# A change to a kernel

A Trainium2 kernel in raw Bass. Each change is traced through the code before it is run; then its result is given, and at the end why.

## The inputs

From the reference program:

~~~python
D_MODEL = 1024
BATCH = 1
SEQ = 256
DEPTH = 1
DEC_BATCH = 1
DEC_SEQ = 1024
PAST_LEN = 128
D_MIX = D_MODEL
CONV_W = D_MIX // 2
CONV_K = 3
N_HEADS = 4
V_DIM = (D_MIX // 2) // N_HEADS
QK_DIM = V_DIM // 2
QK_W = N_HEADS * QK_DIM
V_W = N_HEADS * V_DIM
N_GATES = 4
CHUNK = 128
N_EXPERTS = 16
EXPERT_FF = 1024
CAPACITY_FACTOR = 2
EPS = 1e-6
SPLITS = (CONV_W, 2 * CONV_W, 3 * CONV_W,
          3 * CONV_W + QK_W, 3 * CONV_W + 2 * QK_W,
          3 * CONV_W + 2 * QK_W + V_W, 3 * CONV_W + 2 * QK_W + 2 * V_W)
D_IN = 3 * CONV_W + 2 * QK_W + 2 * V_W + N_GATES * N_HEADS
kernel_name = "hybrid_conv_mlstm_ec_moe_encoder"
_drawn_inputs = setup_inputs
def setup_inputs(seed: int = 0) -> dict:
    key = jax.random.key(seed)
    ks = jax.random.split(key, 16)
    f32 = jnp.float32
    x_prompt = jax.random.normal(ks[0], (BATCH, SEQ, D_MODEL), f32)
    x_sample = jax.random.normal(ks[1], (DEC_BATCH, DEC_SEQ, D_MODEL), f32)
    norm1_g = 1.0 + 0.05 * jax.random.normal(ks[2], (DEPTH, D_MODEL), f32)
    w_in = jax.random.normal(ks[3], (DEPTH, D_MODEL, D_IN), f32) * D_MODEL ** -0.5
    conv_w = jax.random.normal(ks[4], (DEPTH, CONV_K, CONV_W), f32) * CONV_K ** -0.5
    i_bias = 0.1 * jax.random.normal(ks[5], (DEPTH, 2, N_HEADS), f32)
    f_bias = jnp.linspace(3.0, 6.0, N_HEADS, dtype=f32)[None, None, :] + \
        0.1 * jax.random.normal(ks[6], (DEPTH, 2, N_HEADS), f32)
    gate_bias = jnp.stack([i_bias[:, 0], f_bias[:, 0], i_bias[:, 1], f_bias[:, 1]], axis=1)
    head_norm_g = 1.0 + 0.05 * jax.random.normal(ks[7], (DEPTH, V_W), f32)
    w_out = jax.random.normal(ks[8], (DEPTH, D_MIX, D_MODEL), f32) * D_MIX ** -0.5
    norm2_g = 1.0 + 0.05 * jax.random.normal(ks[9], (DEPTH, D_MODEL), f32)
    w_router = jax.random.normal(ks[10], (DEPTH, D_MODEL, N_EXPERTS), f32) * D_MODEL ** -0.5
    w_gate = jax.random.normal(ks[11], (DEPTH, N_EXPERTS, D_MODEL, EXPERT_FF), f32) * D_MODEL ** -0.5
    w_up = jax.random.normal(ks[12], (DEPTH, N_EXPERTS, D_MODEL, EXPERT_FF), f32) * D_MODEL ** -0.5
    w_down = jax.random.normal(ks[13], (DEPTH, N_EXPERTS, EXPERT_FF, D_MODEL), f32) * EXPERT_FF ** -0.5
    final_g = 1.0 + 0.05 * jax.random.normal(ks[14], (D_MODEL,), f32)
    return {"x_prompt": x_prompt, "x_sample": x_sample, "norm1_g": norm1_g, "w_in": w_in,
            "conv_w": conv_w, "gate_bias": gate_bias, "head_norm_g": head_norm_g, "w_out": w_out,
            "norm2_g": norm2_g, "w_router": w_router, "w_gate": w_gate, "w_up": w_up,
            "w_down": w_down, "final_g": final_g}
def setup_inputs(seed=0):
    import zlib
    import numpy as np
    out = dict(_drawn_inputs(seed))
    spreads = {}
    factors = {'head_norm_g': 2.889, 'norm2_g': 3.206}
    for name, (base, spread) in spreads.items():
        noise = np.random.default_rng([zlib.crc32(name.encode()), seed]).standard_normal(out[name].shape)
        drawn = base * np.exp(spread * noise) if base else spread * noise
        out[name] = __import__('jax').numpy.asarray(drawn.astype(out[name].dtype))
    for name, factor in factors.items():
        out[name] = (out[name] * factor).astype(out[name].dtype)
    return out
~~~

## The kernel

This version passes the check below. Parts that the changes do not touch are left out, as marked.

~~~python
from contextlib import ExitStack
import concourse.bass as bass
from concourse import mybir
ALU = mybir.AluOpType
ACT = mybir.ActivationFunctionType
AX_X = mybir.AxisListType.X
F32 = mybir.dt.float32
F32R = mybir.dt.float32r
BF16 = mybir.dt.bfloat16
U32 = mybir.dt.uint32
P = 128
NEG = -1.0e30
# ... lines 13 to 19 left out
def hybrid_conv_mlstm_moe(nc, x_prompt, x_sample, norm1_g, w_in, conv_w, gate_bias, head_norm_g, w_out,
                          norm2_g, w_router, w_gate, w_up, w_down, final_g, y_prompt, y_sample):
    D = x_prompt.shape[2]
    SP_, SS_ = x_prompt.shape[1], x_sample.shape[1]
    T = SP_ + SS_
    KD = D // P
    NT = T // P
    NTP = SP_ // P
    CW = conv_w.shape[2]
    H = gate_bias.shape[2]
    DV = (D // 2) // H
    DK = DV // 2
    QK = H * DK
    VW = H * DV
    NE = w_gate.shape[1]
    FF = w_gate.shape[3]
    KF = FF // P
    CAPP, CAPS = 2 * SP_ // NE, 2 * SS_ // NE
    NC = CAPP + CAPS
    EPS = 1e-6
# ... lines 40 to 42 left out
    ROWS = 36
# ... lines 44 to 59 left out
    BATCHES = [(0, 2), (2, 6), (6, NT)]
# ... lines 61 to 74 left out
    for j, (kind, _, part) in enumerate(chunks):
# ... lines 76 to 107 left out
    with out:
# ... lines 109 to 112 left out
        psum = out.enter_context(nc.psum_tensor("psum", [P, 8, 512], F32))
        ident = keep("ident", [P, P])
        colS = keep("colS", [P, 36, 40])
        zrow = keep("zrow", [ROWS, 1])
        aff = keep("aff", [P, NT, NE])
# ... lines 118 to 140 left out
        KEPT = [("gbias", [P, 1], F32), ("cw", [P, 3, CW // P], F32), ("g1c", [P, KD], F32), ("mst", [ROWS, NT], F32),
                ("st1", [P, 4, NT], F32), ("eps1", [P, 1], F32)]
# ... lines 143 to 153 left out
        def narrow(kind, k, t0, w):
            off = kind * SP_ + t0 if t0 < SP_ else 2 * SP_ + kind * (T - SP_) + t0 - SP_
            return b["hn_nar"][:, k, off:off + w]
        LOW, HIGH, EVERY = 0, 1, slice(0, KD)
# ... lines 158 to 164 left out
        assert T - SP_ == D
# ... lines 166 to 176 left out
        d.update(overlay(at_weights + 5 * SLOT, ("xs", [P, 2, D], F32)))
        d.update(overlay(at_stage, ("x1", [P, 2, D], F32)))
        d.update(overlay(at_conv, ("tk", [P, 2, D], F32), ("g2b", [P, D], F32)))
        scan_small = [("negm", [P, 2, 2 * H, P], F32), ("SD", [P, 2 * H, P], F32), ("hgc", [P, H], F32),
                      ("g2c", [P, KD], F32), ("wr", [P, KD, NE], F32), ("sm", [P, 2, 16], F32),
                      ("ms", [P, 2, 3, H + 1], F32), ("nlm", [P, 2], F32)]
# ... lines 183 to 186 left out
        assert size(scan_small) <= size(GATES) and size(scan_in) <= size(STATES) and size(scan_work) <= size(TAPS)
        d.update(overlay(at_gates, *scan_small))
        d.update(overlay(at_states, *scan_in))
        d.update(overlay(at_taps, *scan_work))
        d.update(overlay(size(HN[:1]), ("router", [P, KD, T], F32)))
# ... lines 192 to 197 stand in the diff
        og = d["og"][:, 2, SP_:T].rearrange("p (s n) -> p s n", s=2)
        g2b = d["g2b"][:, :]
        def out_raw(k):
            return d["woraw0"][:, k, :] if k < 4 else d["woraw4"][:, k, SP_:T]
        def out_hi(k):
            if k < 4:
                return d[("woh0", "woh2")[k // 2]][:, k % 2, :]
            return d["woh4"][:, k, SP_:T]
        def out_lo(k):
            return d["wol0"][:, k, :] if k < 4 else d["wol4"][:, k, SP_:T]
        HALF2, PROMPT = 32, 64
        SEL = PROMPT + NE
        AFF = keep("AFF", [SEL, SS_ // 2])
        GV = keep("GV", [SEL, P])
        GI = keep("GI", [SEL, P], U32)
        GIF = keep("GIF", [SEL, P])
# ... lines 214 to 221 left out
        f = stage_buffers([
# ... lines 223 to 226 left out
            ("hc", [P, KF, 2, CAPS], F32R), ("hbf", [P, KF, CAPS], BF16),
# ... lines 228 to 240 left out
        FINAL_BATCHES = [(0, 4), (4, NT)]
# ... lines 242 to 245 left out
        S = {n: sem("s_" + n) for n in (
            "bar act_ch dve_ch pool_ch "
            "x_in0 x_in1 x_in2 g1_in g1_small const zeroed small_in sumsq rooted xn_done xT_ps hn_hi hn_lo hn_nar "
# ... lines 249 to 251 left out
            "ld0 ld1 ldm0 ldm1 ld_mix0 ld_mix1 ld_x0 ld_x1 padded qs_done s_ps e_exp e_done sd_done num_ps router "
            "den_done hb_done ht_done hsum mix_done mixT_ps mxh_done mxl_done o_ps x1_done "
# ... lines 254 to 262 left out
        ld_mix, ld_x = (S["ld_mix0"], S["ld_mix1"]), (S["ld_x0"], S["ld_x1"])
        wo_in, st_out = (S["wo_in0"], S["wo_in4"], S["wo_in5"], S["wo_in6"], S["wo_in7"]), (S["st_out0"], S["st_out1"])
        x1_out, tk_out = (S["x1_out0"], S["x1_out1"]), (S["tk_out0"], S["tk_out1"])
# ... lines 266 to 282 left out
        ORDER = list(range(NTP, NT)) + list(range(NTP))
        NS = NT - NTP
# ... lines 285 to 289 left out
        def joint(m):
            return m >= NS
        LATE = NS - 1
# ... lines 293 to 314 left out
        def _(sp):
# ... lines 316 to 398 left out
            def load_x(n):
                if n >= 2:
                    sp.wait_ge(S["x1_done"], 2 * (n - 1))
                sp.dma_start(d["xs"][:, n % 2, :], x_chunk[ORDER[n]]).then_inc(ld_x[n % 2], 16)
# ... lines 403 to 434 left out
            def load_weights(e, s, first=False):
                for j in range(NB):
                    if first and j == 0:
                        sp.wait_ge(S["o_ps"], 2 * NT)
# ... lines 439 to 476 left out
            sp.wait_ge(S["f_out"], 16 * NS)
        @block.gpsimd
        def _(pool):
# ... lines 480 to 483 left out
            pool.memset(b["eps1"][:, :], EPS).then_inc(S["const"], 1)
# ... lines 485 to 497 left out
            def store_group(i):
                _, kind, part, m, t0, w = pgroups[i]
# ... lines 500 to 511 left out
                if i == of_chunk[2][-1]:
                    pool.wait_ge(S["rows_nat"], 1)
                    pool.wait_ge(S["rows_exp"], 9)
                    with nc.allow_non_contiguous_dma(reason="one decay a chunk"):
                        for dr in range(2):
# ... lines 517 to 519 left out
                            last = (P - 1, 0)[dr]
# ... lines 521 to 544 left out
            def late_tokens(m):
                if m == LATE:
                    pool.wait_ge(S["g2b_in"], 16)
                else:
                    pool.wait_ge(S["aff_done"], NT)
                pool.wait_ge(S["tk_scaled"], m - LATE + 1)
                pool.tensor_tensor(d["tk"][:, m % 2, :], d["tk"][:, m % 2, :], g2b, ALU.mult
                                   ).then_inc(S["tk_done"], 1)
                pool.wait_ge(S["tk_done"], m + 1)
# ... lines 554 to 580 left out
            for n in range(NT + 2):
                if n >= 2:
                    m = n - 2
                    t = tokens_of(m)
                    pool.wait_ge(S["x1_done"], 2 * (m + 1))
                    pool.dma_start(acc_d[t, :], d["x1"][:, m % 2, :]).then_inc(x1_out[m % 2], 16)
# ... lines 587 to 592 left out
                elif n >= 2 and m < LATE:
                    pool.wait_ge(S["tk_done"], m + 1)
# ... lines 595 to 597 left out
            for s in range(2):
                pool.wait_ge(x1_out[s], 16 * (NT // 2))
# ... lines 600 to 618 left out
            def scatter(e):
                pool.wait_ge(S["y_done"], e + 1)
                settle()
                pool.indirect_dma_start(acc_d, bass.IndirectOffsetOnAxis(ap=f["idx"][:, 1, 0:1], axis=0),
                                        f["yt"][:, :], None, compute_op=ALU.add).then_inc(S["scat"], 16)
                pool.indirect_dma_start(acc_quarters, bass.IndirectOffsetOnAxis(ap=f["idx"][:, 1, 1:2], axis=0),
                                        f["yp"][:, :], None, compute_op=ALU.add).then_inc(S["scat"], 16)
# ... lines 626 to 629 left out
            def expert(e, first=False, last=False):
# ... lines 631 to 645 left out
                pool.wait_ge(S["idx_cp"], 1 + 3 * e + (2 if last else 3))
# ... lines 647 to 673 left out
            pool.wait_ge(S["f_out"], 16 * NS)
# ... lines 675 to 680 left out
        def _(act):
            ch = Chain(act, S["act_ch"])
            def tokens_high(n):
                act.wait_ge(S["xT_ps"], n + 1)
                act.activation(b["hn_hi"][:, :, n * P:(n + 1) * P], psum[:, 2 * (n % 2):2 * (n % 2) + 2, :]
                               .rearrange("p a (k t) -> p (a k) t", k=4), ACT.Copy).then_inc(S["hn_hi"], 1)
            def token_sums(i, lo, hi):
                act.wait_ge(x_in[i], 16 * (BATCHES[i][1] - BATCHES[i][0]))
# ... lines 689 to 693 left out
            def root(i):
                lo, hi = BATCHES[i]
                act.wait_ge(S["sumsq"], hi)
                act.activation(b["st1"][:, 1, lo:hi], b["st1"][:, 0, lo:hi], ACT.Sqrt, bias=b["eps1"][:, 0:1]
                               ).then_inc(S["rooted"], 1)
# ... lines 699 to 780 left out
            for i in range(9, len(pgroups)):
# ... lines 782 to 787 left out
                if i == of_chunk[-1][-1]:
# ... lines 789 to 792 left out
                    act.activation(b["TM"][r, :], b["TM"][r, :], ACT.Ln, bias=1.0).then_inc(S["soft"], 1)
# ... lines 794 to 796 left out
                if i in EXPS_AT:
# ... lines 798 to 801 left out
                    act.activation(b["R"][0:H, q, :], src[0:H, :], ACT.Exp, scale=scale).then_inc(S["rows_exp"], 1)
                    for lo, hi in seqs:
                        act.activation(reverse(b["R"][32:32 + H, q, :], lo, hi), natural(src[32:32 + H, :], lo, hi),
                                       ACT.Exp, scale=scale).then_inc(S["rows_exp"], 1)
                if i == of_chunk[3][2]:
                    for k in range(3):
                        act.wait_ge(S["colT_ps"], k + 1)
                        n = min(12, 3 * NT - 12 * k)
                        act.activation(colS[:, 12 * k:12 * k + n, 0:ROWS],
                                       psum[:, k, 0:480].rearrange("p (a c) -> p a c", c=40)[:, 0:n, 0:ROWS], ACT.Copy
                                       ).then_inc(S["col_done"], 1)
            def exponentials(n):
# ... lines 814 to 818 left out
                for r in range(2 * H):
                    dr, h = r // H, r % H
                    i = act.activation(d["E"][:, n % 2, r, :], d["negm"][:, n % 2, r, :], ACT.Exp,
                                       bias=colS[:, colslot(ORDER[n], 0), 32 * dr + h:32 * dr + h + 1])
                i.then_inc(S["e_exp"], 1)
            def out_high(k):
# ... lines 825 to 830 left out
                act.activation(out_hi(k), out_raw(k), ACT.Copy, scale=d["hgc"][:, k - 4:k - 3] if k >= 4 else 1.0
                               ).then_inc(S["wo_hi"], 1)
            def conv_high(n):
                act.wait_ge(ld_mix[n % 2], 16 * 2 * (n // 2 + 1))
                if n >= 2:
                    act.wait_ge(S["o_ps"], 2 * (n - 1))
                act.activation(mxh[:, n % 2, 0:4, :], cvs[:, n % 2, :, :], ACT.Copy).then_inc(S["mxh_done"], 1)
            def heads_high(n):
                act.wait_ge(S["mixT_ps"], n + 1)
                act.activation(mxh[:, n % 2, 4:8, :], psum[:, 5, :].rearrange("p (k t) -> p k t", k=4),
                               ACT.Copy).then_inc(S["mxh_done"], 1)
            def columns_out(m, h):
                act.wait_ge(S["xT_ps2"], 2 * m + h + 1)
                if h == 0 and m >= 1:
                    act.wait_ge(S["lg_part"], m)
                act.activation(d["xT"][:, 4 * h:4 * h + 4, :], psum[:, 6 + h, :].rearrange("p (k t) -> p k t", k=4),
                               ACT.Copy).then_inc(S["xT_done"], 1)
            def logit_parts(m):
                act.wait_ge(S["lg_part"], m + 1)
                if m >= 1:
                    act.wait_ge(S["lg_ps"], m)
                act.activation(quarter_sums, psum[:, logit_bank(m), SP_:SP_ + P], ACT.Copy).then_inc(S["part_done"], 1)
            def token_squares(m):
                act.wait_ge(S["x1_done"], 2 * (m + 1))
                if m >= 1:
                    act.wait_ge(S["sum2"], m)
                act.activation(d["junk"][:, :], d["x1"][:, m % 2, :], ACT.Square, scale=D ** -0.5,
                               accum_out=d["ms"][:, m % 2, 0, H:H + 1]).then_inc(S["sum2"], 1)
            def scaled_tokens(m):
                act.wait_ge(tk_out[m % 2], 16 * (m // 2))
                if not joint(m):
                    act.wait_ge(S["lgmax"], m + 1)
                act.activation(d["tk"][:, m % 2, :], d["x1"][:, m % 2, :], ACT.Copy, scale=d["ms"][:, m % 2, 1, H:H + 1]
                               ).then_inc(S["tk_scaled"], 1)
            def softmax_terms(m):
                act.wait_ge(S["lgmax"], m + 1)
# ... lines 867 to 885 stand in the diff
                        act.wait_ge(S["ht_done"], n)
                    for h in range(H):
                        i = act.activation(d["hb"][:, h, :], psum[:, 3 + h % 2, VPAD * (h // 2):VPAD * (h // 2) + DV],
                                           ACT.Copy, scale=d["sm"][:, n % 2, 4 + by_half(h):5 + by_half(h)])
# ... lines 890 to 892 left out
                    if n >= 2:
                        logit_parts(n - 2)
                    act.wait_ge(S["ht_done"], n + 1)
                    if n >= 1:
                        act.wait_ge(S["hsum"], n)
                    for h in range(H):
                        i = act.activation(d["junkh"][:, h, :], d["ht"][:, h, :], ACT.Square, scale=DV ** -0.5,
                                           accum_out=d["ms"][:, n % 2, 0, h:h + 1])
                    i.then_inc(S["hsum"], 1)
                    if n == 0:
# ... lines 903 to 927 stand in the diff
                if j >= RING:
                    act.wait_ge(S["gu_ps"], 8 * e + 2 * ((j - RING) // 2) + 2)
                elif not first and j < 2:
                    act.wait_ge(S["gu_ps"], 8 * e)
                elif not first:
                    act.wait_ge(S["dn_ps"], 4 * e + j - 5)
                act.activation(f["ehi"][:, j % RING, :], f["eraw"][:, raw_slot(s, j), :], ACT.Copy
                               ).then_inc(S["ehi"], 1)
            def narrow_tokens(e, s):
                act.wait_ge(S["xc_hi"], 3 * e + 3)
                act.activation(f["xb"][:, s, :, :], xc[s][:, :, 0, :].bitcast(F32), ACT.Copy
                               ).then_inc(S["xb_done"], 1)
            def tokens_high(e, s, g, bank):
                act.wait_ge(S["exT_ps"], 3 * e + g + 1)
                act.activation(token_slots(xc[s][:, :, 0, :], g), token_psum(bank, g), ACT.Copy
                               ).then_inc(S["xc_hi"], 1)
            def y_out(e):
                act.wait_ge(S["dn_ps"], 4 * e + 4)
                act.wait_ge(S["idx_cp"], 1 + 3 * e + 3)
                for h in range(2):
                    act.activation(f["yt"][:, 512 * h:512 * h + 512], psum[:, 4 + h, :], ACT.Copy,
                                   scale=f["gcol"][:, 0:1])
                act.activation(f["yp"][:, :], psum[:, 6, 0:CH], ACT.Copy, scale=f["gcol"][:, 1:2]
                               ).then_inc(S["y_done"], 1)
            def final_sums(k0, k1):
                for k in range(k0, k1):
# ... lines 954 to 963 left out
            def expert(e, s, h3, first=False, last=False):
                def ahead(j):
                    if not last:
# ... lines 967 to 970 left out
                for p in range(4):
# ... lines 972 to 979 left out
                    act.activation(f["hc"][:, 2 * p:2 * p + 2, 0, :], f["hid"][:, 2 * p:2 * p + 2, 0:CAPS], ACT.Copy
                                   ).then_inc(S["hc_hi"], 1)
                    act.activation(f["hbf"][:, 2 * p:2 * p + 2, :], f["hid"][:, 2 * p:2 * p + 2, 0:CAPS], ACT.Copy
# ... lines 983 to 1003 left out
            k0, k1 = FINAL_BATCHES[1]
            act.wait_ge(S["f_sum"], k1)
            act.activation(fs[:, 1, k0:k1], fs[:, 0, k0:k1], ACT.Sqrt, bias=eps).then_inc(S["f_root"], 1)
# ... lines 1007 to 1013 left out
            act.activation(fl[:, 1, 1:2], psum[:, 7, 0:1], ACT.Sqrt, bias=eps).then_inc(S["f_root"], 1)
            act.wait_ge(S["f_sq"], 2)
            act.activation(fl[:, 1, 0:1], fl[:, 0, 0:1], ACT.Sqrt, bias=eps).then_inc(S["f_root"], 1)
        @block.vector
        def _(dve):
            ch = Chain(dve, S["dve_ch"])
            def inverse_root(r, v, t):
                ch(dve.tensor_scalar(v, v, EPS, None, ALU.add))
                ch(dve.tensor_scalar(r.bitcast(U32), v.bitcast(U32), -0.5, float(0x5f3759df), ALU.mult, ALU.add))
                c = 1.0
                for _ in range(3):
                    ch(dve.tensor_tensor(t, r, r, ALU.mult))
                    ch(dve.tensor_tensor(t, t, v, ALU.mult))
                    ch(dve.scalar_tensor_tensor(r, t, -3.0 * c * c, r, ALU.add, ALU.mult))
                    c = -2.0 * c ** 3
                ch(dve.tensor_scalar(r, r, 1.0 / c, None, ALU.mult))
            def polish(r, v, t):
                ch(dve.reciprocal(r, r))
                ch(dve.tensor_tensor(t, r, r, ALU.mult))
                ch(dve.scalar_tensor_tensor(t, t, -0.5, v, ALU.mult, ALU.mult))
                ch(dve.scalar_tensor_tensor(r, t, 1.5, r, ALU.add, ALU.mult))
# ... lines 1035 to 1040 left out
            def token_roots(i):
# ... lines 1042 to 1044 left out
                dve.wait_ge(S["rooted"], i + 1)
# ... lines 1046 to 1084 left out
            def gate_rows():
# ... lines 1086 to 1097 left out
                for c in range(NT):
                    t = slice(c * P, (c + 1) * P)
                    i = dve.tensor_tensor_scan(b["LF"][:, t], b["LF"][:, t], zero, 0.0, ALU.add, ALU.add)
# ... lines 1101 to 1103 left out
                for c in range(NT):
                    t = slice(c * P, (c + 1) * P)
                    if c in starts:
                        ch(dve.memset(b["mst"][:, c:c + 1], 0.0))
                    else:
                        ch(dve.tensor_tensor(b["mst"][:, c:c + 1], last_col(b["MM"], c - 1),
                                             last_col(b["LF"], c - 1), ALU.add))
                    ch(dve.tensor_tensor_scan(b["MM"][:, t], b["LI"][:, t], zero, b["mst"][:, c:c + 1],
                                              ALU.max, ALU.add))
# ... lines 1113 to 1125 left out
                dve.tensor_tensor(b["LF"][:, :], b["LF"][:, :], b["MM"][:, :], ALU.add).then_inc(S["rows_t"], 1)
# ... lines 1127 to 1140 left out
            def update_states(i):
                dve.wait_ge(S["u_ps"], i + 1)
                if True:
                    if i >= 1:
                        dve.wait_ge(st_out[(i - 1) % 2], 32 * ((i - 1) // 2 + 1))
                    for dr, c in ((0, fwd[i]), (1, bwd[i])):
                        for pr in range(2):
# ... lines 1148 to 1150 left out
                            else:
                                k = dve.scalar_tensor_tensor(new, b["ST"][:, i % 2, dr, pr, 0:VA],
                                                             b["dcb"][:, dr, pr, c:c + 1],
                                                             psum[:, 1 + dr, VPAD * pr:VPAD * pr + VA],
                                                             ALU.mult, ALU.add)
# ... lines 1156 to 1161 stand in the diff
                    ch(dve.max(best, AFF[rows, 0:width]))
                    ch(dve.max_index(GI[rows, 8 * r:8 * r + 8], best, AFF[rows, 0:width]))
                    if (r + 1) * 8 < count:
                        ch(dve.match_replace(AFF[rows, 0:width], best, AFF[rows, 0:width], -2.0))
            def residual(n, h):
                dve.wait_ge(S["o_ps"], 2 * n + h + 1)
                if h == 0:
                    dve.wait_ge(ld_x[n % 2], 16 * (n // 2 + 1))
                    if n >= 2:
                        dve.wait_ge(x1_out[n % 2], 16 * (n // 2))
                        if n - 2 < LATE:
                            dve.wait_ge(S["tk_done"], n - 1)
                        else:
                            dve.wait_ge(S["tk_scaled"], 1)
# ... lines 1176 to 1178 left out
                dve.tensor_tensor(d["x1"][:, n % 2, 512 * h:512 * h + 512], psum[:, 6 + h, :],
                                  d["xs"][:, n % 2, 512 * h:512 * h + 512], ALU.add).then_inc(S["x1_done"], 1)
# ... lines 1181 to 1194 left out
            def router_weights():
                dve.wait_ge(S["cst_in"], 16 * 3)
                dve.memset(router[:, :, NE:QUARTERS], 0.0)
                dve.tensor_tensor(router[:, :, 0:NE], d["wr"][:, :, :], d["g2c"][:, :].rearrange("p (k a) -> p k a", a=1)
                                  .to_broadcast([P, KD, NE]), ALU.mult)
                ch(dve.tensor_tensor(expert_sum, ident[:, 0:NE], ident[:, QUARTERS:QUARTERS + NE], ALU.add))
                for j in (2, 3):
                    i = dve.tensor_tensor(expert_sum, expert_sum, ident[:, QUARTERS * j:QUARTERS * j + NE], ALU.add)
                    if j == 2:
                        ch(i)
                i.then_inc(S["router"], 1)
# ... lines 1206 to 1220 left out
            def head_sums(n):
# ... lines 1222 to 1225 left out
                for h in range(H):
                    i = dve.scalar_tensor_tensor(d["ht"][:, h, :],
                                                 psum[:, 1 + h % 2, VPAD * (h // 2):VPAD * (h // 2) + DV],
                                                 d["sm"][:, n % 2, by_half(h):by_half(h) + 1], d["hb"][:, h, :], ALU.mult, ALU.add)
                i.then_inc(S["ht_done"], 1)
# ... lines 1231 to 1235 left out
            def head_roots(n):
                s, m = n % 2, n - 2
                dve.wait_ge(S["hsum"], n + 1)
                if n >= 2:
                    dve.wait_ge(S["sum2"], m + 1)
                    inverse_root(d["ms"][:, s, 1, :], d["ms"][:, s, 0, :], d["ms"][:, s, 2, :])
                    logit_bias(m)
                else:
                    inverse_root(d["ms"][:, s, 1, 0:H], d["ms"][:, s, 0, 0:H], d["ms"][:, s, 2, 0:H])
            def head_mix(n):
# ... lines 1246 to 1249 left out
                for h in range(H):
                    i = dve.scalar_tensor_tensor(d["mix"][:, h, :], d["ht"][:, h, :], d["ms"][:, s, 1, h:h + 1],
                                                 og[:, s, h * DV:(h + 1) * DV], ALU.mult, ALU.mult)
                i.then_inc(S["mix_done"], 1)
            def heads_low(n):
                dve.wait_ge(S["mxh_done"], 2 * n + 2)
                dve.tensor_tensor(mxl[:, n % 2, 4:8, :], psum[:, 5, :].rearrange("p (k t) -> p k t", k=4),
# ... lines 1257 to 1263 stand in the diff
            def logit_bias(m):
                dve.tensor_tensor(logit_max[:, m, 0:1], d["nlm"][:, m % 2:m % 2 + 1], d["ms"][:, m % 2, 1, H:H + 1], ALU.mult
                                  ).then_inc(S["lgmax"], 1)
            def affinities(m):
                dve.wait_ge(S["exps"], m + 1)
                ch(dve.reciprocal(logit_max[:, m, 2:3], logit_max[:, m, 1:2]))
                dve.tensor_scalar(aff[:, m, :], aff[:, m, :], logit_max[:, m, 2:3], None, ALU.mult
                                  ).then_inc(S["aff_done"], 1)
            def tokens_out(m):
# ... lines 1273 to 1277 left out
                dve.scalar_tensor_tensor(d["tk"][:, q, :], d["x1"][:, q, :], d["ms"][:, q, 1, H:H + 1], g2b,
                                         ALU.mult, ALU.mult).then_inc(S["tk_done"], 1)
            gate_rows()
            for j in range(2, NCH):
# ... lines 1282 to 1286 left out
                if j == NCH - 2:
                    dve.wait_ge(S["padded"], 1)
                    dve.memset(d["vs"][:, :, :, DV:VPAD], 1.0)
                    ch(dve.memset(d["ms"][:, :, 0, H:H + 1], 1.0))
                if chunks[j][0] == "gc" and chunks[j][2] == 0:
                    dve.wait_ge(S["colT_ps"], 3)
                    dve.wait_ge(S["rows_out"], 16 * 6)
                    for m in range(2):
                        for col in (0, SP_ + 1, SP_ + 2, T + 3):
                            i = dve.memset(b["CU"][:, m, col:col + 1], 0.0)
                    ch(i)
                for i in of_chunk[j]:
# ... lines 1299 to 1302 left out
                    _, kind, part, m, t0, w = pgroups[i]
# ... lines 1304 to 1307 left out
                    off = 1 if t0 < SP_ else 3
                    if kind == "u":
# ... lines 1310 to 1312 left out
                        if i in (of_chunk[j][2], of_chunk[j][5]):
                            dve.wait_ge(S["ev_dve"], ev_at[i][1])
                            for s0, n, o in ((0, SP_, 0), (SP_, SS_, 2)):
# ... lines 1316 to 1319 left out
                                ch(dve.scalar_tensor_tensor(cv, x[1], tap[1], cv, ALU.mult, ALU.add))
                                ch(dve.scalar_tensor_tensor(cv, x[2], tap[2], cv, ALU.mult, ALU.add))
# ... lines 1322 to 1345 left out
            ch(dve.memset(GIF[:, :], 0.0))
            ch(dve.memset(AFF[:, :], -1.0))
            out_low(4)
            out_low(5)
# ... lines 1350 to 1356 stand in the diff
                        heads_low(0)
                        out_low(6)
                        out_low(7)
                    if n + 1 < NT:
                        decayed_scores(n + 1)
                    head_sums(n)
                    conv_low(n)
                if 2 <= n < NT:
                    logit_peak(m)
# ... lines 1366 to 1402 stand in the diff
            ch(dve.tensor_copy(GV[PROMPT:SEL, 0:CAPS - CAPP].rearrange("p (a n) -> p a n", n=CAPP),
                               gates.rearrange("p (a n) -> p a n", a=1).to_broadcast([NE, 3, CAPP])))
            for j in range(4):
                dve.tensor_scalar(GIF[PROMPT:SEL, CAPP * j:CAPP * (j + 1)], first, 4.0, float(j), ALU.mult, ALU.add)
            dve.tensor_copy(GIF[0:NE, :], GI[0:NE, :])
            dve.tensor_copy(GV2[:, :], GV[HALF2:HALF2 + NE, ::-1])
            ch(dve.tensor_scalar(GI2[:, :], GI[HALF2:HALF2 + NE, ::-1], float(half), None, ALU.add))
            dve.tensor_tensor(from_first[:, :], GV[0:NE, :], GV2[:, :], ALU.is_ge)
            ch(dve.tensor_tensor(GIF[0:NE, :], GIF[0:NE, :], GI2[:, :], ALU.subtract))
            ch(dve.tensor_tensor(GIF[0:NE, :], GIF[0:NE, :], from_first[:, :], ALU.mult))
            dve.scalar_tensor_tensor(GIF[0:NE, :], GIF[0:NE, :], float(SP_), GI2[:, :], ALU.add, ALU.add
                                     ).then_inc(S["topk"], 1)
            dve.tensor_tensor(GV[0:NE, :], GV[0:NE, :], GV2[:, :], ALU.max).then_inc(S["topk"], 1)
# ... lines 1416 to 1424 stand in the diff
            def low(e, s, j):
                dve.wait_ge(S["ehi"], NB * e + j + 1)
                dve.tensor_tensor(f["elo"][:, j % RING, :], f["eraw"][:, raw_slot(s, j), :],
                                  f["ehi"][:, j % RING, :].bitcast(F32), ALU.subtract).then_inc(S["elo"], 1)
# ... lines 1429 to 1433 left out
            def sum_up(e, i):
# ... lines 1435 to 1437 left out
                dve.tensor_reduce(f["gu"][:, (i // 2) % 2, i % 2, :, :], both, AX_X, ALU.add).then_inc(S["gu_add"], 1)
# ... lines 1439 to 1444 left out
            def hidden_low(e, p):
                dve.wait_ge(S["hc_hi"], 4 * e + p + 1)
                dve.tensor_tensor(f["hc"][:, 2 * p:2 * p + 2, 1, :], f["hid"][:, 2 * p:2 * p + 2, 0:CAPS],
# ... lines 1448 to 1456 left out
            def expert(e, s, first=False, last=False):
                for p in range(4):
# ... lines 1459 to 1461 left out
                    else:
                        hidden_low(e, p - 1)
                        low(e, s, 2 * p + 4)
                        if p < 3 and not last:
# ... lines 1466 to 1469 left out
                    if p == 3 and not last:
# ... lines 1471 to 1473 left out
                if not last:
# ... lines 1475 to 1498 left out
            dve.scalar_tensor_tensor(f["yp"][:, :], psum[:, 6, 0:CH], f["gcol"][:, 1:2], f["xgp"][:, :],
                                     ALU.mult, ALU.add).then_inc(S["f_row"], 1)
            for h in range(2):
                c = slice(512 * h, 512 * h + 512)
                dve.scalar_tensor_tensor(f["yt"][:, c], psum[:, 4 + h, :], f["gcol"][:, 0:1], f["xg"][:, c],
                                         ALU.mult, ALU.add).then_inc(S["f_row"], 1)
            scale_final(NT - 2, NT)
            dve.wait_ge(S["f_sq"], 2)
            dve.tensor_scalar(fl[:, 2, 0:1], fl[:, 0, 0:1], EPS, None, ALU.add)
            dve.wait_ge(S["f_root"], 3)
            ch(dve.tensor_scalar(fl[:, 2, 1:2], psum[:, 7, 0:1], EPS, None, ALU.add))
            polish(fl[:, 1, :], fl[:, 2, :], fl[:, 4, :])
# ... lines 1511 to 1515 left out
        def _(pe):
            pe.wait_ge(S["const"], 1)
            def transpose_tokens(n):
# ... lines 1519 to 1521 left out
                for k in range(KD):
                    i = pe.transpose(psum[:, 2 * (n % 2) + k // 4, (k % 4) * P:(k % 4 + 1) * P],
                                     b["xa"][:, n, k * P:(k + 1) * P], ident[:, :])
                i.then_inc(S["xT_ps"], 1)
            def transpose_keys(i):
# ... lines 1527 to 1531 left out
                for dr in range(2):
                    for pr in range(2):
                        tr = pe.transpose(psum[:, 0, dr * QK + pr * P:dr * QK + (pr + 1) * P],
                                          b["kT1"][:, i % 2, dr, pr, :], ident[:, :])
                tr.then_inc(S["kT_ps"], 1)
            def chunk_sums(i):
# ... lines 1538 to 1540 left out
                for dr in range(2):
                    for pr in range(2):
                        for half in range(2):
                            h = 2 * pr + half
                            mm = pe.matmul(psum[64 * half:64 * half + 64, 1 + dr, VPAD * pr:VPAD * pr + VA],
                                           b["wk"][:, dr, h, :], b["v1"][:, i % 2, dr, h, 0:VA], start=True, stop=True)
                mm.then_inc(S["u_ps"], 1)
            def project(n, h, k0=0, k1=KD):
                if k0 == 0 and h == 0:
                    pe.wait_ge(S["cvl_done"], n + 1)
# ... lines 1551 to 1556 stand in the diff
                    if k == 4:
                        pe.wait_ge(S["mxl_done"], n + 1)
                    xh, xl = mxh[:, n % 2, k, :], mxl[:, n % 2, k, :]
# ... lines 1560 to 1566 stand in the diff
                pe.wait_ge(ld[n % 2], 16 * NLD * (n // 2 + 1))
                if n >= 1:
                    pe.wait_ge(S["sd_done"], n)
                for h in range(H):
                    mm = pe.matmul(psum[:, 0, h * P:(h + 1) * P], d["kTs"][:, n % 2, h // 2, :],
                                   d["qz"][:, n % 2, h, :], start=True, stop=True)
                mm.then_inc(S["s_ps"], 1)
            def transpose_rows(m, h):
                pe.wait_ge(S["x1_done"], 2 * m + h + 1)
                for k in range(4):
                    tr = pe.transpose(psum[:, 6 + h, k * P:(k + 1) * P],
                                      d["x1"][:, m % 2, 512 * h + k * P:512 * h + (k + 1) * P], ident[:, :])
                tr.then_inc(S["xT_ps2"], 1)
            def logit_products(m):
                pe.wait_ge(S["xT_done"], 2 * m + 2)
                if m == 0:
                    pe.wait_ge(S["router"], 1)
                if joint(m):
                    pe.wait_ge(S["ht_done"], NT)
                else:
                    pe.wait_ge(S["mxl_done"], m + 2)
                for k in range(KD):
                    rows = slice(QUARTERS * (k % 4), QUARTERS * (k % 4 + 1))
                    mm = pe.matmul(psum[rows, logit_bank(m), SP_:SP_ + P], router[:, k, :], d["xT"][:, k, :],
                                   start=(k < 4), stop=(k >= 4))
                mm.then_inc(S["lg_part"], 1)
# ... lines 1593 to 1598 stand in the diff
                if n >= 1:
                    pe.wait_ge(S["ht_done"], n)
                def numerator(dr, h):
                    return psum[:, 1 + 2 * dr + h % 2, VPAD * (h // 2):VPAD * (h // 2) + VA]
                for dr in range(2):
# ... lines 1604 to 1606 left out
                for dr in range(2):
                    for h in range(H):
                        rows = slice(64 * (h % 2), 64 * (h % 2) + 64)
# ... lines 1610 to 1613 left out
            def transpose_heads(n):
# ... lines 1615 to 1621 left out
                for h in range(H):
                    tr = pe.transpose(psum[:, 5, h * P:(h + 1) * P], d["mix"][:, h, :], ident[:, :])
                tr.then_inc(S["mixT_ps"], 1)
            def weight_columns(i):
                j, kind, _, m, _, _ = pgroups[i]
                if kind == "gate":
                    return slice(0, GATE_ROWS)
                return slice(0, CH) if kind in ("v", "o") else slice(m * P, (m + 1) * P)
            def result(i):
                _, kind, _, _, _, w = pgroups[i]
                return psum[0:GATE_ROWS, bank(i), 0:w] if kind == "gate" else psum[:, bank(i), 0:w]
            def tokens_in(i):
                _, kind, _, m, t0, w = pgroups[i]
# ... lines 1635 to 1675 left out
            for i, (j, kind, part, m, t0, w) in enumerate(pgroups):
# ... lines 1677 to 1702 left out
                if i == of_chunk[2][-1]:
                    pe.wait_ge(S["rows_nat"], 1)
                    pe.wait_ge(S["rows_exp"], 9)
                    for c in range(NT):
                        for q in range(3):
                            a = colslot(c, q)
                            tr = pe.transpose(psum[:, a // 12, (a % 12) * 40:(a % 12) * 40 + ROWS],
                                              b["R"][:, q, c * P:(c + 1) * P], ident[0:ROWS, 0:ROWS])
                            if a % 12 == 11 or a == 3 * NT - 1:
                                tr.then_inc(S["colT_ps"], 1)
            for n in range(1, NT + 2):
# ... lines 1714 to 1721 left out
                if n == 1:
                    project(0, 0, 0, 4)
                    project(0, 1, 0, 4)
                    project(0, 0, 4, KD)
                elif n <= NT:
                    project(n - 1, 0, 0, 2)
                if n >= 2:
                    logit_products(n - 2)
                if 2 <= n <= NT:
# ... lines 1731 to 1748 stand in the diff
                    transpose_rows(0, 0)
                if n < NT:
                    transpose_heads(n)
            pe.wait_ge(S["aff_done"], NT)
            for i in range(NTP):
                tr = pe.transpose(psum[0:NE, 1, i * P:(i + 1) * P], aff[:, NS + i, :], ident[:, :])
            tr.then_inc(S["choiceT_ps"], 1)
            for _ in range(56):
                pe.transpose(psum[:, 2, 0:P], ident[:, :], ident[:, :])
            barrier(pe, 1)
            pe.wait_ge(S["topk"], 1)
            pe.transpose(psum[:, 5, 0:SEL], GIF[:, :], ident[0:SEL, 0:SEL]).then_inc(S["choiceT_ps"], 1)
            pe.wait_ge(S["topk"], 2)
            pe.transpose(psum[:, 4, 0:SEL], GV[:, :], ident[0:SEL, 0:SEL]).then_inc(S["choiceT_ps"], 1)
            for _ in range(48):
                pe.transpose(psum[:, 2, 0:P], ident[:, :], ident[:, :])
            def token_columns(e, g, bank):
# ... lines 1766 to 1773 left out
                for k, x in enumerate(rows):
                    tr = pe.transpose(psum[:, bank, k * P:(k + 1) * P], x, ident[:, :])
                tr.then_inc(S["exT_ps"], 1)
# ... lines 1777 to 1787 left out
            def down(e, s, q):
                j = 8 + q
                last = q == 3
                def full_columns(kk, h):
                    return slice(kk * D + 512 * h, kk * D + 512 * h + 512)
                def high_rows():
                    for kk in range(2):
                        for a in range(2):
                            for h in range(2):
                                mm = pe.matmul(psum[:, 4 + h, :], f["hc"][:, 2 * q + kk, a, :],
                                               f["ehi"][:, j % RING, full_columns(kk, h)],
                                               start=(q == 0 and kk == 0 and a == 0),
                                               stop=(last and kk == 1 and a == 1), skip_group_check=True)
# ... lines 1801 to 1807 left out
                def prompt_rows():
                    for kk in range(2):
                        k = 2 * q + kk
                        for i in range(4):
                            c = slice(kk * D + CH * i, kk * D + CH * (i + 1))
                            mm = pe.matmul(psum[CAPP * i:CAPP * (i + 1), 6, 0:CH], f["hid"][:, k, CAPS:NC],
# ... lines 1814 to 1883 left out
~~~

## The check

Each version is built for the chip and then run in the instruction-level simulator with its race detector on. The run must end, and the outputs must be finite and agree with the reference within bounds. A version can fail by a data race, a semaphore race, a deadlock, NaN or inf, wrong values, a read of memory that it has not written, or a refusal by the build. The simulator fills memory that was never written with NaN and refuses most reads of bytes that still belong to an earlier tile.

## Change 1, to the kernel above

~~~diff
--- before.py
+++ after.py
@@ -192,6 +192,7 @@
         router = d["router"][:, 3, 0:SP_].rearrange("p (k e) -> p k e", k=KD)
         quarter_sums, expert_sum = d["router"][:, 2, 0:P], d["router"][:, 2, P:P + NE]
         QUARTERS = SP_ // KD
+        spare_col = d["router"][:, 2, SP_ - 1:SP_]
         mxh = d["mxh"][:, 2:4, SP_:T].rearrange("p s (k t) -> p s k t", k=KD)
         mxl = d["mxl"][:, 0:2, SP_:T].rearrange("p s (k t) -> p s k t", k=KD)
         cvs = d["cvs"][:, 1, SP_:T].rearrange("p (s k t) -> p s k t", s=2, k=4)
@@ -867,19 +868,33 @@
                 act.activation(aff[:, m, :], psum[:, logit_bank(m), 0:NE], ACT.Exp, bias=logit_max[:, m, 0:1],
                                scale=d["ms"][:, m % 2, 1, H:H + 1],
                                accum_out=logit_max[:, m, 1:2]).then_inc(S["exps"], 1)
+            def residual_out(m, h):
+                act.wait_ge(S["o_ps"], 2 * m + h + 1)
+                if h == 0:
+                    act.wait_ge(x1_out[m % 2], 16 * (m // 2))
+                    if m - 2 < LATE:
+                        act.wait_ge(S["tk_done"], m - 1)
+                    else:
+                        act.wait_ge(S["tk_scaled"], 1)
+                        act.wait_ge(S["sum2"], m - 1)
+                act.activation(d["x1"][:, m % 2, 512 * h:512 * h + 512], psum[:, 6 + h, :], ACT.Copy
+                               ).then_inc(S["x1_done"], 1)
+            half_width = SS_ // 2
             for k in range(4):
                 out_high(k)
             for n in range(3):
                 exponentials(n)
             for n in range(NT + 2):
+                if n >= NT:
+                    columns_out(n - 2, 1)
                 if n == NT + 1:
-                    columns_out(n - 2, 1)
+                    act.activation(spare_col, b["eps1"][:, 0:1], ACT.Sqrt)
                 if n >= 2:
                     token_squares(n - 2)
-                    if n <= NT:
-                        columns_out(n - 2, 1)
-                    if n >= NT:
-                        logit_parts(n - 2)
+                if 2 <= n < NT:
+                    columns_out(n - 2, 1)
+                if n >= NT:
+                    logit_parts(n - 2)
                 if n < NT:
                     act.wait_ge(S["den_done"], n + 1)
                     if n >= 1:
@@ -903,25 +918,38 @@
                         conv_high(0)
                         for k in range(4, KD):
                             out_high(k)
+                if n == NT - 1:
+                    act.wait_ge(S["choiceT_ps"], NS - 1)
+                    for i, w in ((0, half_width), (1, half_width - P)):
+                        act.activation(AFF[HALF2 * i:HALF2 * i + NE, 0:w], psum[0:NE, (0, 4)[i], 0:w], ACT.Copy
+                                       ).then_inc(S["aff_out"], 1)
                 if n >= 2 and not joint(n - 2):
                     softmax_terms(n - 2)
+                if n == NT - 1:
+                    residual_out(n - 1, 0)
                 if 1 <= n < NT - 2:
                     exponentials(n + 2)
+                if n == NT:
+                    residual_out(n - 1, 0)
                 if 1 <= n <= NT:
                     columns_out(n - 1, 0)
-                if n == NT - 1:
-                    act.wait_ge(S["choiceT_ps"], 1)
-                    for i in range(NS // 4):
-                        act.activation(AFF[HALF2 * i:HALF2 * i + NE, :], psum[0:NE, (0, 4)[i], :], ACT.Copy
-                                       ).then_inc(S["aff_out"], 1)
                 if n < NT:
                     heads_high(n)
                 if n == NT - 1:
+                    residual_out(n - 1, 1)
                     scaled_tokens(LATE)
+                if n == NT:
+                    residual_out(n - 1, 1)
+            act.wait_ge(S["sum2"], NT)
+            act.activation(d["ms"][:, :, 1, H:H + 1], d["ms"][:, :, 0, H:H + 1], ACT.Sqrt, bias=b["eps1"][:, 0:1]
+                           ).then_inc(S["rooted"], 1)
+            act.activation(spare_col, b["eps1"][:, 0:1], ACT.Exp)
             for m in range(NS, NT):
                 softmax_terms(m)
             for m in range(NS, NT):
                 scaled_tokens(m)
+            act.wait_ge(S["choiceT_ps"], NS + 1)
+            act.activation(AFF[PROMPT:SEL, 0:SP_], psum[0:NE, 1, 0:SP_], ACT.Copy).then_inc(S["aff_out"], 1)
             arrive(act)
             def high(e, s, h3, j, first=False):
                 act.wait_ge(er[raw_slot(s, j)], 16 * (h3 + raw_loads(s, j) + 1))
@@ -1156,6 +1184,7 @@
                     k.then_inc(S["st_upd"], 1)
                     dve.wait_ge(S["st_upd"], i + 2)
             both_halves, half = slice(0, HALF2 + NE), SS_ // 2
+            ROUNDS_BEFORE = 10
             def choose(rows, width, count, r0, r1):
                 for r in range(r0, r1):
                     best = GV[rows, 8 * r:8 * r + 8]
@@ -1257,7 +1286,9 @@
                                   mxh[:, n % 2, 4:8, :].bitcast(F32), ALU.subtract).then_inc(S["mxl_done"], 1)
             def last_roots():
                 dve.wait_ge(S["sum2"], NT)
-                inverse_root(d["ms"][:, :, 1, H:H + 1], d["ms"][:, :, 0, H:H + 1], d["ms"][:, :, 2, H:H + 1])
+                ch(dve.tensor_scalar(d["ms"][:, :, 0, H:H + 1], d["ms"][:, :, 0, H:H + 1], EPS, None, ALU.add))
+                dve.wait_ge(S["rooted"], len(BATCHES) + 1)
+                polish(d["ms"][:, :, 1, H:H + 1], d["ms"][:, :, 0, H:H + 1], d["ms"][:, :, 2, H:H + 1])
             def logit_peak(m):
                 dve.wait_ge(S["lg_ps"], m + 1)
                 ch(dve.tensor_reduce(d["nlm"][:, m % 2:m % 2 + 1], psum[:, logit_bank(m), 0:NE], AX_X, ALU.max, negate=True))
@@ -1350,7 +1381,8 @@
             for n in range(NT + 2):
                 s, m = n % 2, n - 2
                 if n == NT:
-                    choose(both_halves, half, CAPS, 1, 4)
+                    choose(both_halves, half, CAPS, 2, 5)
+                    logit_peak(m)
                 if 1 <= n < NT:
                     denominators(n)
                     if n == 1:
@@ -1366,37 +1398,36 @@
                 if 1 <= n < NT:
                     head_roots(n)
                     head_mix(n)
-                if 1 <= n <= NT:
+                if 1 <= n <= NS:
                     residual(n - 1, 0)
                 if 2 <= n < NT:
                     affinities(m)
                 if n == NT - 1:
                     dve.wait_ge(S["aff_out"], NS // 4)
-                    choose(both_halves, half, CAPS, 0, 1)
-                if n == NT:
-                    logit_peak(m)
-                    choose(both_halves, half, CAPS, 4, 6)
+                    dve.wait_ge(S["choiceT_ps"], NS)
+                    last = slice(half - P, half)
+                    ch(dve.tensor_copy(AFF[HALF2:HALF2 + NE, last], psum[0:NE, 4, last]))
+                    choose(both_halves, half, CAPS, 0, 2)
                 if 2 <= n < NT - 1:
                     tokens_out(m)
-                if 1 <= n <= NT:
+                if 1 <= n <= NS:
                     residual(n - 1, 1)
                 if 1 <= n < NT:
                     heads_low(n)
                 if n == 1:
                     router_weights()
                 if n == NT + 1:
-                    choose(both_halves, half, CAPS, 6, 7)
+                    choose(both_halves, half, CAPS, 5, ROUNDS_BEFORE)
                     last_roots()
                     logit_bias(m - 1)
                     logit_peak(m)
                     logit_bias(m)
-                    choose(both_halves, half, CAPS, 7, 8)
+                    choose(both_halves, half, CAPS, ROUNDS_BEFORE, ROUNDS_BEFORE + 1)
                     affinities(m - 1)
                     affinities(m)
             arrive(dve)
-            choose(both_halves, half, CAPS, 8, 12)
-            dve.wait_ge(S["choiceT_ps"], 2)
-            ch(dve.tensor_copy(AFF[PROMPT:SEL, 0:SP_], psum[0:NE, 1, 0:SP_]))
+            choose(both_halves, half, CAPS, ROUNDS_BEFORE + 1, 12)
+            dve.wait_ge(S["aff_out"], NS // 4 + 1)
             choose(slice(0, SEL), half, CAPS, 12, CAPS // 8)
             first = GI[PROMPT:SEL, CAPS - CAPP:CAPS]
             gates = GV[PROMPT:SEL, CAPS - CAPP:CAPS]
@@ -1416,9 +1447,9 @@
             def by_expert(t2):
                 return t2.rearrange("p (a n) -> p n a", n=PROMPT)[:, 0:NE, :]
             dve.wait_ge(S["bar"], 5)
-            dve.wait_ge(S["choiceT_ps"], 3)
+            dve.wait_ge(S["choiceT_ps"], NS + 2)
             dve.tensor_copy(IDX[:, :, :], by_expert(psum[:, 5, 0:2 * PROMPT])).then_inc(S["sel_done"], 1)
-            dve.wait_ge(S["choiceT_ps"], 4)
+            dve.wait_ge(S["choiceT_ps"], NS + 3)
             dve.tensor_copy(GC[:, :, :], by_expert(psum[:, 4, 0:2 * PROMPT])).then_inc(S["sel_done"], 1)
             dve.wait_ge(S["sel_done"], 1)
             dve.tensor_scalar(last_idx[:, :], IDX[:, NE - 1, 0:1], -float(SP_), None, ALU.add)
@@ -1551,6 +1582,9 @@
                 if k0 == 0 and n >= 1:
                     pe.wait_ge(S["xT_done"], 2 * (n - 1) + h + 1)
                 c = slice(512 * h, 512 * h + 512)
+                if k0 == 0 and joint(n):
+                    pe.wait_ge(ld_x[n % 2], 16 * (n // 2 + 1))
+                    pe.matmul(psum[:, 6 + h, :], ident[:, :], d["xs"][:, n % 2, c], start=True, stop=False)
                 for k in range(k0, k1):
                     if n == 0:
                         pe.wait_ge(S["wo_lo"], k + 1)
@@ -1560,7 +1594,7 @@
                     wh, wl = out_hi(k)[:, c], out_lo(k)[:, c]
                     for a, (x, w) in enumerate(((xh, wh), (xh, wl), (xl, wh))):
                         mm = pe.matmul(psum[:, 6 + h, :], x, w,
-                                       start=(k == 0 and a == 0), stop=(k == KD - 1 and a == 2))
+                                       start=(k == 0 and a == 0 and not joint(n)), stop=(k == KD - 1 and a == 2))
                 if k1 == KD:
                     mm.then_inc(S["o_ps"], 1)
             def scores(n):
@@ -1593,6 +1627,8 @@
             def logits(m):
                 pe.wait_ge(S["part_done"], m + 1)
                 pe.matmul(psum[:, logit_bank(m), 0:NE], quarter_sums, expert_sum, start=True, stop=True).then_inc(S["lg_ps"], 1)
+            def transpose_affinities(i):
+                return pe.transpose(psum[0:NE, (0, 4)[i // 4], (i % 4) * P:(i % 4 + 1) * P], aff[:, i, :], ident[:, :])
             def numerators(n):
                 pe.wait_ge(S["sd_done"], n + 1)
                 pe.wait_ge(S["qs_done"], n + 1)
@@ -1731,18 +1767,21 @@
                     project(n - 1, 0, 2, 4)
                 if n >= 2:
                     logits(n - 2)
+                if n == NT - 1:
+                    pe.wait_ge(S["aff_done"], NS - 1)
+                    pe.wait_ge(S["ht_done"], NT)
+                    for i in range(NS - 1):
+                        transpose_affinities(i).then_inc(S["choiceT_ps"], 1)
                 if 2 <= n <= NT:
                     project(n - 1, 0, 4, KD)
-                    project(n - 1, 1, 0, 4)
-                if 2 <= n <= NT:
-                    transpose_rows(n - 1, 0)
+                    project(n - 1, 1, 0, 1)
                 if n == NT - 1:
                     pe.wait_ge(S["aff_done"], NS)
-                    pe.wait_ge(S["ht_done"], NT)
-                    for i in range(NS):
-                        tr = pe.transpose(psum[0:NE, (0, 4)[i // 4], (i % 4) * P:(i % 4 + 1) * P], aff[:, i, :],
-                                          ident[:, :])
-                    tr.then_inc(S["choiceT_ps"], 1)
+                    pe.wait_ge(S["aff_out"], NS // 4)
+                    transpose_affinities(NS - 1).then_inc(S["choiceT_ps"], 1)
+                if 2 <= n <= NT:
+                    project(n - 1, 1, 1, 4)
+                    transpose_rows(n - 1, 0)
                 if n <= NT:
                     project(n - 1, 1, 4, KD)
                 if n == 1:
~~~

### Trace

1. Hunks in order.
 - `spare_col` names router row 2, column 255.
 - ACT gains `residual_out`, dummy `Sqrt`/`Exp` on `spare_col`, two AFF copies with widths 512 and 384, a root over `ms[:, :, 1, H]` that increments `rooted`, and the prompt AFF copy (`aff_out`).
 - DVE gains `ROUNDS_BEFORE`, and `last_roots` becomes an add plus `polish`.
 - DVE's `choose` rounds move, `residual` stops at chunk 7, and DVE copies AFF's last 128 columns.
 - The `choiceT_ps` thresholds become NS+2 and NS+3.
 - PE adds x through an identity matmul for joint chunks and splits the affinity transposes (banks 0 and 4).

2. Constants: NT=10, NS=8, LATE=7, H=4, half=512, CAPS//8=16. Rounds run 0-2, 2-5, 5-10, 10-11, 11-12, 12-16, each once and in order. `spare_col` is column 255, while `quarter_sums` ends at 128 and `expert_sum` at 144, so it overlaps neither. The dummy activations read only `eps1`. Closed.

3. Is the identity matmul a proper start of its group? For n=8 and 9, k0==0 occurs once per half: `project(n-1, 0, 0, 2)` and `project(n-1, 1, 0, 1)`. It has `start=True`, and the k==0 matmul then carries `not joint(n)`, so start is False. The Trainium skill's PSUM page says the first matmul clears the bits and later ones accumulate; that holds here. The bank is free because `xT_done` is waited just before. `xs` is covered by `ld_x` at 16*5=80. Its reuse by weights waits `o_ps` 2*NT, which follows these reads on PE. Closed.

4. Does `residual_out` overwrite live x1? For m=8 it waits `x1_out[0]` 64 (chunks 0, 2, 4, 6) and `tk_done` 7. `tokens_out` runs for n=2..8, giving exactly 7 increments. `token_squares(6)` precedes that through `sum2` in `head_roots(8)`. For m=9 it waits `tk_scaled` 1 and `sum2` 8. PE's transposes of the old chunk precede `o_ps`, since matmuls complete in program order. Closed.

5. Can the two writers of `x1_done` mix? DVE gives 16. ACT's 17th follows `token_squares(7)`, which waits for 16. The thresholds cannot be met by the wrong increments.

6. Deadlock at n=9?
 - PE passes `logits(7)` and waits `aff_done` 7 (DVE n=8) and `ht_done` 10. `transpose_heads(9)` depends on numerators(9); their call is in left-out lines ahead of the printed tail.
 - PE then transposes chunks 0..6, so `choiceT_ps`=7. ACT waits 7 and copies AFF, giving `aff_out`=2.
 - ACT runs `softmax_terms(7)`, needing `lgmax` 8 from DVE's `head_roots(9)`. DVE `affinities(7)` gives `aff_done` 8.
 - PE meanwhile finishes `project(8, 0, 4, KD)`, so `o_ps`=17. ACT `residual_out(8, 0)` gives `x1_done`=17.
 - PE transposes chunk 7 (`choiceT_ps`=8), then rows (8,0), project(8,1) with `o_ps`=18, and heads. ACT takes columns, `heads_high(9)`, then `residual_out(8, 1)`.

 Every wait points to earlier work. Closed.

7. At n=10, ACT takes `columns_out(8, 1)`, whose source `transpose_rows(8, 1)` needs `x1_done` 18, already given. It then does squares and `logit_parts(8)`, which free PE's `logits(8)` and project(9,0). `o_ps`=19 frees `residual_out(9, 0)` and then rows (9,0). `o_ps`=20 frees half 1. No cycle appears in the printed lines.

8. AFF's last part: PE writes bank 4 columns 384:512 after `aff_out` 2, so ACT has left the bank. DVE waits `choiceT_ps` 8 before reading, so PE has left it too. DVE may read PSUM, and the operands are fp32. The prompt copy on ACT writes partitions 64:80, while DVE works on rows 0:48. DVE waits `aff_out` 3 before using them. `choiceT_ps` counts 8, 9 (prompt), 10 (GIF), 11 (GV), matching the waits. Closed.

9. New root. ACT executes:
 `act.wait_ge(S["sum2"], NT)`
 `act.activation(d["ms"][:, :, 1, H:H + 1], d["ms"][:, :, 0, H:H + 1], ACT.Sqrt, bias=b["eps1"][:, 0:1])`.
 Its output columns last served `tokens_out(6)` (before `tk_done` 7), `scaled_tokens(7)`, `softmax_terms(7)` and `logit_bias(7)`, all ordered earlier. The output side closes.

10. Who else touches the input, `ms[:, :, 0, H]`? `last_roots` on DVE:
 `dve.wait_ge(S["sum2"], NT)`
 `ch(dve.tensor_scalar(d["ms"][:, :, 0, H:H + 1], d["ms"][:, :, 0, H:H + 1], EPS, None, ALU.add))`
 and only afterwards `dve.wait_ge(S["rooted"], len(BATCHES) + 1)`, i.e. 4. The add is in place: its output is the very column that ACT's Sqrt reads. Both engines are released by the same `sum2` value 10, set by `token_squares(9)`. Does anything else put the Sqrt before the add? DVE's preceding work at n=11 is `choose(..., 5, ROUNDS_BEFORE)`, which works on AFF, GV and GI and has no wait on ACT. The last earlier DVE wait is `logit_peak(8)` on `lg_ps` 9, which follows `logit_parts(8)` at ACT's n=10, before the Sqrt. `logit_peak(9)`, which follows `logit_parts(9)`, comes after `last_roots`, and that too precedes the Sqrt. The `rooted` wait comes after the write.

11. Could the reverse order hold, the add before the Sqrt? ACT waits only `sum2` 10, which ACT itself posts; no DVE signal from the add is awaited. So a DVE write and an ACT read of the same SBUF bytes are unordered both ways. The Trainium skill's architecture page says engines are independent and synchronise only through semaphores. The tail's similar code differs: there `tensor_scalar(fl[:, 2, 0:1], fl[:, 0, 0:1], ...)` writes another column.

12. Values: if the add came first, the Sqrt would take v+2·EPS, with EPS 1e-6. `polish` then takes a Newton step towards 1/sqrt(v+EPS), so numbers would barely move. The fault is therefore the race itself, not wrong values.

13. Weighing: projections, residual, AFF and counts close; no earlier deadlock, semaphore race or refusal shows. The unordered in-place add on `ms[:, :, 0, H]` against ACT's Sqrt exists on every schedule, though it may be separated in time by five `choose` rounds. The forecast is a data race report there.

Verdict before the run: it fails with a data race (chance of passing: 9 in 100).

### Result

The version failed with a data race.

~~~text
RaceCondition: Single-core race (core 0)
READ(ms) without proper synchronization with prior op WRITE(ms) which is DVE instruction #682, but this READ is only synchronized with DVE instructions through #656.
Prior Instruction I-3694 : DVE TensorScalarPtr wait:S[s_sum2]>=10 out=[dt.float32@ms_set+4:[[30, 128], [15, 2]]] in=[dt.float32@ms_set+4:[[30, 128], [15, 2]], 0.000001] op0=AluOpType.add reverse0=False op1=AluOpType.bypass reverse1=False apply_transpose=False is_tensor_scalar_addr=False is_scalar_tensor_tensor=False is_tensor_tensor_scan=False negate_second_output=False  update:S[s_dve_ch]++1
Current Instruction I-1961 : ACT Activation wait:S[s_sum2]>=10 out=[dt.float32@ms_set+9:[[30, 128], [15, 2]]] in=[dt.float32@ms_set+4:[[30, 128], [15, 2]], dt.float32@eps1_set:[[1, 128], [1, 1]], 1, 0] func=ActivationFunctionType.Sqrt  update:S[s_rooted]++1
~~~

## Why change 1 failed

Another version passed the same check. Against the failing version:

~~~diff
--- before.py
+++ after.py
@@ -1286,9 +1286,9 @@
                                   mxh[:, n % 2, 4:8, :].bitcast(F32), ALU.subtract).then_inc(S["mxl_done"], 1)
             def last_roots():
                 dve.wait_ge(S["sum2"], NT)
-                ch(dve.tensor_scalar(d["ms"][:, :, 0, H:H + 1], d["ms"][:, :, 0, H:H + 1], EPS, None, ALU.add))
+                ch(dve.tensor_scalar(d["ms"][:, :, 2, 0:1], d["ms"][:, :, 0, H:H + 1], EPS, None, ALU.add))
                 dve.wait_ge(S["rooted"], len(BATCHES) + 1)
-                polish(d["ms"][:, :, 1, H:H + 1], d["ms"][:, :, 0, H:H + 1], d["ms"][:, :, 2, H:H + 1])
+                polish(d["ms"][:, :, 1, H:H + 1], d["ms"][:, :, 2, 0:1], d["ms"][:, :, 2, H:H + 1])
             def logit_peak(m):
                 dve.wait_ge(S["lg_ps"], m + 1)
                 ch(dve.tensor_reduce(d["nlm"][:, m % 2:m % 2 + 1], psum[:, logit_bank(m), 0:NE], AX_X, ALU.max, negate=True))
@@ -1792,7 +1792,7 @@
             for i in range(NTP):
                 tr = pe.transpose(psum[0:NE, 1, i * P:(i + 1) * P], aff[:, NS + i, :], ident[:, :])
             tr.then_inc(S["choiceT_ps"], 1)
-            for _ in range(56):
+            for _ in range(48):
                 pe.transpose(psum[:, 2, 0:P], ident[:, :], ident[:, :])
             barrier(pe, 1)
             pe.wait_ge(S["topk"], 1)
~~~

`last_roots` and the new ACT root are released by one value: both wait `S["sum2"]` at 10, and nothing orders the root against the add in `last_roots`. The DVE add `dve.tensor_scalar(d["ms"][:, :, 0, H:H + 1], d["ms"][:, :, 0, H:H + 1], EPS, None, ALU.add)` writes in place the column that ACT's Sqrt reads. In the message, I-3694 writes `ms_set+4` and I-1961 reads `ms_set+4`. The DVE wait on `S["rooted"]` comes only after the add, and ACT awaits no DVE signal from it. ACT's knowledge of DVE ended at #656, while the write is #682.

The passing kernel also added EPS in place, inside `inverse_root`. It was protected because no ACT instruction read that column after the last `sum2`; the root was formed on DVE.

The repair sends the sum to `d["ms"][:, :, 2, 0:1]` (offset 10) and hands that to `polish`. Column `0, H` is then only read by both engines, so this cures the race.

The rule, from the Trainium skill's overview: engines synchronise only through semaphores. The missing order is real on a chip, but the code's arithmetic bounds the damage. Sqrt sees v+EPS or v+2·EPS, with EPS 1e-6, and `polish` takes a Newton step against v+EPS, so values would hardly move (not run).

The trace in hindsight. Step 10 decided it: "Both engines are released by the same `sum2` value 10", with the add in place on the column that Sqrt reads; step 11 closed the other direction. Recounted: `x1_done` 16 from DVE, `choiceT_ps` 8, 9, 10 and 11, and five `choose` rounds from 5 to 10 all hold. Step 6 rested on left-out lines for the `numerators` call. The result settles that nothing in those lines orders the pair. The repaired version keeps the other printed changes of change 1 and passes, which supports the closures in steps 3 to 8 in the simulator. Step 12's estimate stays not run.

To carry over. When a computation is moved to a second engine and both engines wait the same semaphore value, check whether the first engine still updates the shared input in place before it waits for the second engine's result.
